# A change to a kernel

A Trainium2 kernel in raw Bass. Each change is traced through the code before it is run; then its result is given, and at the end why.

## The inputs

From the reference program:

~~~python
D_MODEL = 2048
BATCH = 1
SEQ = 512
DEPTH = 1
DEC_BATCH = 1
DEC_SEQ = 64
PAST_LEN = 256
CHUNK = 64
RMS_EPS = 1e-6
ROPE_BASE = 10000.0
MIX_WIDTH = D_MODEL
RET_WIDTH = MIX_WIDTH // 2
RET_HEADS = 8
RET_DV = RET_WIDTH // RET_HEADS
RET_DK = RET_DV
MLSTM_WIDTH = MIX_WIDTH - RET_WIDTH
MLSTM_HEADS = 4
MLSTM_DV = MLSTM_WIDTH // MLSTM_HEADS
MLSTM_DK = MLSTM_DV // 2
IN_SIZES = (RET_HEADS * RET_DK, RET_HEADS * RET_DK, RET_WIDTH, RET_WIDTH,
            MLSTM_HEADS * MLSTM_DK, MLSTM_HEADS * MLSTM_DK, MLSTM_WIDTH, MLSTM_WIDTH,
            MLSTM_HEADS, MLSTM_HEADS)
IN_COLS = sum(IN_SIZES)
PEER_HEADS = 8
PEER_QDIM = 256
N_KEYS = 128
N_EXPERTS = N_KEYS * N_KEYS
PEER_TOPK = 16
EXPERT_BLOCK = 128
PLE_DIM = 256
kernel_name = 'hymba_retention_mlstm_peer_stream_step'
_drawn_inputs = setup_inputs
def setup_inputs(seed: int = 0) -> dict:
    key = jax.random.key(seed)
    ks = jax.random.split(key, 32)
    def nrm(k, shape, scale):
        return scale * jax.random.normal(k, shape, jnp.float32)
    b_gates = jnp.concatenate([
        nrm(ks[10], (DEPTH, MLSTM_HEADS), 0.1),
        jnp.linspace(3.0, 6.0, MLSTM_HEADS, dtype=jnp.float32)[None, :] + nrm(ks[11], (DEPTH, MLSTM_HEADS), 0.1)],
        axis=-1)
    return {
        'x_prompt': nrm(ks[0], (BATCH, SEQ, D_MODEL), 1.0),
        'x_sample': nrm(ks[1], (DEC_BATCH, DEC_SEQ, D_MODEL), 1.0),
        'p_prompt': nrm(ks[2], (DEPTH, BATCH, SEQ, PLE_DIM), 1.0),
        'p_sample': nrm(ks[3], (DEPTH, DEC_BATCH, DEC_SEQ, PLE_DIM), 1.0),
        'state_ret': nrm(ks[4], (DEPTH, DEC_BATCH, RET_HEADS, RET_DK, RET_DV), 1.0),
        'state_mlstm_C': nrm(ks[5], (DEPTH, DEC_BATCH, MLSTM_HEADS, MLSTM_DK, MLSTM_DV), 0.5),
        'state_mlstm_n': nrm(ks[6], (DEPTH, DEC_BATCH, MLSTM_HEADS, MLSTM_DK), 0.5),
        'state_mlstm_m': nrm(ks[7], (DEPTH, DEC_BATCH, MLSTM_HEADS), 1.0),
        'g_mix': 1.0 + nrm(ks[8], (DEPTH, D_MODEL), 0.05),
        'w_in': nrm(ks[9], (DEPTH, D_MODEL, IN_COLS), D_MODEL ** -0.5),
        'b_gates': b_gates,
        'g_ret': 1.0 + nrm(ks[12], (DEPTH, RET_WIDTH), 0.05),
        'g_mlstm': 1.0 + nrm(ks[13], (DEPTH, MLSTM_WIDTH), 0.05),
        'w_out': nrm(ks[14], (DEPTH, MIX_WIDTH, D_MODEL), MIX_WIDTH ** -0.5),
        'g_ffn': 1.0 + nrm(ks[15], (DEPTH, D_MODEL), 0.05),
        'w_peer_q': nrm(ks[16], (DEPTH, D_MODEL, PEER_HEADS * PEER_QDIM), D_MODEL ** -0.5),
        'peer_keys1': nrm(ks[17], (DEPTH, N_KEYS, PEER_QDIM // 2), (PEER_QDIM // 2) ** -0.5),
        'peer_keys2': nrm(ks[18], (DEPTH, N_KEYS, PEER_QDIM // 2), (PEER_QDIM // 2) ** -0.5),
        'peer_u': nrm(ks[19], (DEPTH, N_EXPERTS, D_MODEL), D_MODEL ** -0.5),
        'peer_v': nrm(ks[20], (DEPTH, N_EXPERTS, D_MODEL), 0.5),
        'g_ple': 1.0 + nrm(ks[21], (DEPTH, D_MODEL), 0.05),
        'w_ple_gate': nrm(ks[22], (DEPTH, D_MODEL, D_MODEL), D_MODEL ** -0.5),
        'w_ple_proj': nrm(ks[23], (DEPTH, PLE_DIM, D_MODEL), PLE_DIM ** -0.5),
        'g_final': 1.0 + nrm(ks[24], (D_MODEL,), 0.05),
    }
def setup_inputs(seed=0):
    import zlib
    import numpy as np
    out = dict(_drawn_inputs(seed))
    spreads = {}
    factors = {'g_ple': 6.676}
    for name, (base, spread) in spreads.items():
        noise = np.random.default_rng([zlib.crc32(name.encode()), seed]).standard_normal(out[name].shape)
        drawn = base * np.exp(spread * noise) if base else spread * noise
        out[name] = __import__('jax').numpy.asarray(drawn.astype(out[name].dtype))
    for name, factor in factors.items():
        out[name] = (out[name] * factor).astype(out[name].dtype)
    return out
~~~

## The kernel

This version passes the check below. Parts that the changes do not touch are left out, as marked.

~~~python
# ... lines 1 to 3 stand in the diff
from concourse import mybir
F32 = mybir.dt.float32
U32 = mybir.dt.uint32
ALU = mybir.AluOpType
ACT = mybir.ActivationFunctionType
AX_X = mybir.AxisListType.X
P = 128
D = 2048
KT = D // P
PROMPT, SAMPLE = 512, 64
NB = PROMPT // P + 1
SB = NB - 1
PAST = 256
EPS = 1e-6
RH, RD = 8, 128
MH, MK, MV = 4, 128, 256
# ... lines 20 to 27 left out
GROUPS = [[0], [1, 2], [3, SB]]
MAXB = 2
WQ = 4
KQ = KT // WQ
CG = 512
ZG = ZC // CG
DG = D // CG
G_RV, G_MK, G_MV, G_RG, G_MO = 6, 8, 10, 10, 12
IN_COL = [CG * i for i in range(6)] + [4 * RW + CG * i for i in range(4)] + [3 * RW, 3 * RW + CG] + [6 * RW, 6 * RW + CG]
EH, NKEY, TOPK = 8, 128, 16
HH = 2 * EH
NPICK = EH * TOPK
PAIRS = 4
PP = NPICK // PAIRS
PLE = 256
PK = PLE // P
GRP = 8
DEEP = 4
LAG = 12
ROWS = [NPICK // 2 if t == SB else NPICK for t in range(NB)]
ROW0 = [sum(ROWS[:t]) for t in range(NB)]
# ... lines 49 to 57 stand in the diff
    return in_at(g, ZG) + 1 + CHAIN_AT[g][1] * x
def q_at(g, x):
    return out_at(g, DG) + CHAIN_AT[g][1] * x
# ... lines 61 to 67 stand in the diff
NC = sum(n * w for _, n, w in PAIR_ROWS)
LOWEST = -3.0e38
FAR = 1.0e30
# ... lines 71 to 77 stand in the diff
def constants():
    inv = np.float32(10000.0) ** (-np.arange(HALF, dtype=np.float32) / np.float32(HALF))
    pos = np.concatenate([np.arange(PROMPT), PAST + np.arange(SAMPLE), PAST + np.arange(SAMPLE)]).astype(np.float32)
    ang = (pos[:, None] * inv[None, :]).astype(np.float32)
    rope = np.stack([np.cos(ang), np.sin(ang)], 1).astype(np.float32)
    rope = rope.reshape(NB, P, RD).transpose(1, 0, 2).reshape(P, NB * RD)
    i = np.arange(P)
# ... lines 85 to 91 stand in the diff
        down = np.where(i[:, None] < n, np.exp(-(i[:, None] + 1.0) * LOG_GAMMA[None, :]), 0.0) * RD ** -0.5
        gam += [up, down]
    misc = np.concatenate([far, np.eye(P), keep, fold, iota] + gam + [np.ones((P, 1)), rope], 1)
    return {"c_misc": misc.astype(np.float32)}
class Order:
    def __init__(self, nc, eng, name):
        self.eng, self.sem, self.n = eng, nc.alloc_semaphore(name), 0
    def did(self, ins):
        self.n += 1
        ins.then_inc(self.sem, 1)
    def wait(self):
        self.eng.wait_ge(self.sem, self.n)
class Beside:
    def __init__(self, program):
        self.program, self.at = program, -1e9
# ... lines 107 to 112 left out
    def finish(self):
        self.upto(1e9)
def braid(*programs):
    live = [[-1e9, i, p] for i, p in enumerate(programs)]
    while live:
        first = min(live, key=lambda x: (x[0], x[1]))
        yield first[0]
        try:
            first[0] = max(first[0], next(first[2]))
# ... lines 122 to 142 stand in the diff
    def __init__(self):
        self.use0, self.mm0, self.mm_after = {}, {}, []
        mm = 0
        order = []
        for g, grp in enumerate(GROUPS):
# ... lines 148 to 151 left out
        for what, g, groups, per in order:
# ... lines 153 to 156 left out
    def end(self, what, g):
        groups = ZG if what == "in" else DG
        return self.mm_after[self.use0[what, g] + groups - 1]
# ... lines 160 to 163 left out
        for what, g in [("mix", 0), ("ffn", 0), ("mix", 1), ("ffn", 1), ("ple", 0), ("mix", 2), ("ffn", 2),
                        ("ple", 1), ("ple", 2)]:
# ... lines 166 to 174 left out
    return sum(len(x) for x in GROUPS[:g])
def embed_base(e):
    return sum(len(x) for x in EMBEDS[:e])
# ... lines 178 to 182 left out
def build(nc, a, out):
    with ExitStack() as ctx:
        def sb(name, shape, dt=F32):
            return ctx.enter_context(nc.sbuf_tensor(name, shape, dt))
        def sem(name):
            return nc.alloc_semaphore(name)
        ring = sb("ring", [P, 8, D])
        arena = sb("arena", [P, 2 * D + 10240 + 2 * D])
        cx = sb("cx", [P, D])
        W = sb("W", [P, KT, CG])
        actT = sb("actT", [P, KT, MAXB * P])
        misc = sb("misc", [P, NMISC])
        keysT = sb("keysT", [P, 2 * NKEY])
        eidx = sb("eidx", [P, 4, NPICK], U32)
        gate = sb("gate", [P, 4, NPICK])
# ... lines 198 to 210 left out
        gel = sb("gel", [P, DEEP, GRP])
        wts = sb("wts", [P, DEEP, GRP])
        hss, hms, hrt, hrd = (sb(x, [P, RH + MH]) for x in ("hss", "hms", "hrt", "hrd"))
        dens = sb("dens", [P, 4, MH])
# ... lines 215 to 224 stand in the diff
        def hslot(t):
            at = (0, B0, B0 + D, 0, D)[t]
            return arena[:, at:at + D]
        def z(g, j, c0, c1):
# ... lines 229 to 233 left out
        def eslot(t):
            return (0, 1, 2, 3, 0)[t]
# ... lines 236 to 267 left out
        def q_parts(g):
# ... lines 269 to 272 left out
            sc = arena[:, big:big + HH * n * P].rearrange("p (x t) -> p x t", x=HH)
            big += HH * n * P
            return qT, sc, big, small
        def pick_parts(g):
            _, _, big, small = q_parts(g)
# ... lines 278 to 283 left out
        wp = X[:, 0:2 * D].rearrange("p (k d) -> p k d", k=PK)
        ybuf = X[:, 3 * D:4 * D]
        third = X[:, 2 * D:3 * D].rearrange("p (k t) -> p k t", k=KT)
        pin = ybuf[:, 0:3 * PLE].rearrange("p (b c) -> p b c", b=3)
# ... lines 288 to 293 stand in the diff
        mprev = stat[0:MH, 100:100 + NB]
        kept = stat[0:MH, 106:108]
        fin_at = {}
        for e, ts in enumerate(EMBEDS):
# ... lines 298 to 311 left out
        mm = sem("products")
        z_taken, rg_taken, added, q_taken, scored, s_taken, sc_free = (
# ... lines 314 to 317 left out
        g_mm, g_b, g_tr, g_row, r_dve, r_act, r_mm, r_cols = (
            sem("g_" + x) for x in ("mm", "biased", "turned", "rows", "rdve", "ract", "rmm", "cols"))
        roped, tq, te, ps_r, s_r, po_r, pu_r, su, o_c, sq_r, ms_r, rt_r, rd_r, or_n = (
            sem("r_" + x) for x in ("roped", "turned", "te", "scores", "masked", "out", "upd", "s_new", "out_c", "sq",
                                    "mean", "root", "inv", "normed"))
        tm, te_m, mxb, qh, th, te_h, wk, dwx, dwe, ps_m, s_m, po_m, pu_a, pu_b, cu_a, cu, sq_m, ms_m, rt_m, rd_m, om_c = (
            sem("l_" + x) for x in ("turned", "te", "max_bcast", "qhat", "turned_h", "te_h", "wkey", "dw_x", "dw", "scores",
                                    "masked", "out", "upd_a", "upd_b", "c_new_a", "c_new", "sq", "mean", "root", "inv", "out_c"))
        sgd, ob_r, ob_m, pt_r, pt_m, mc_r, mc_m = (
# ... lines 327 to 334 stand in the diff
            sem("e_" + x) for x in ("p_in", "wp_in", "p_turned", "p_copied", "sigmoid", "proj", "scaled", "added"))
        gf_in, f_sq, f_ms, f_rt, f_rs, y_ready, y_out = (
            sem("y_" + x) for x in ("gain_in", "squared", "mean", "rooted", "inverted", "ready", "out"))
        dve_o, act_o = Order(nc, nc.vector, "dve_order"), Order(nc, nc.scalar, "act_order")
        def load_w(sp, w, what, g, after_first=None):
            wv = w.rearrange("(k p) c -> p k c", p=P)
            for i in range(ZG if what == "in" else DG):
                U = prod.use0[what, g] + i
                c0 = IN_COL[i] if what == "in" else i * CG
# ... lines 344 to 383 left out
        def sp_embed(sp, e):
            ts, n, base = EMBEDS[e], len(EMBEDS[e]), embed_base(e)
            if e == 0:
# ... lines 387 to 394 stand in the diff
                if t < SB:
                    sp.dma_start(pin[:, j, :], a["p_prompt"][0, 0, t * P:(t + 1) * P, :]).then_inc(p_in, 16)
                else:
                    for c in range(2):
                        sp.dma_start(pin[c * SAMPLE:(c + 1) * SAMPLE, j, :], a["p_sample"][0, 0]).then_inc(p_in, 16)
# ... lines 400 to 403 left out
            load_w(sp, a["w_ple_gate"][0], "ple", e)
# ... lines 405 to 410 stand in the diff
            sp_chain(sp, 0)
# ... lines 412 to 417 stand in the diff
            sp.wait_ge(c_out, 16 * 2 + 32)
            sp.wait_ge(n_out, 32)
            sp.wait_ge(m_out, 32)
            sp.wait_ge(y_out, 16 * NB)
# ... lines 422 to 447 stand in the diff
                ins = pe.transpose(bank(dst_bank)[:, x * P:(x + 1) * P], src[:, k * P:(k + 1) * P], ident)
            ins.then_inc(n_tr, 1)
        def act_turned(act, what, g, q, j, n, gain, src_bank):
            act.wait_ge(n_tr, counts.quarter0[what, g] + q * n + j + 1)
# ... lines 452 to 462 left out
        def pe_product(pe, what, g, n, lhs, room, at, side=None, after=None):
# ... lines 464 to 677 left out
        def pe_scores(pe, g):
# ... lines 679 to 692 left out
            for i in range(DG):
                U = prod.use0["q", g] + i
                for q in range(WQ):
# ... lines 696 to 700 left out
                    for c in range(4):
# ... lines 702 to 707 left out
                        if q == WQ - 1:
                            ins.then_inc(mm, 1)
                    if q < WQ - 1:
                        ins.then_inc(used[q], 1)
                    if i == 0 and q == 1:
                        pe_h_turn(pe, g, DG - 1)
# ... lines 714 to 719 stand in the diff
                pe.wait_ge(q_taken, (2 + e) * HH)
                pe.wait_ge(s_taken, (2 + e) * HH)
            if e:
                pe.wait_ge(e_sig, DG * base)
                pe.wait_ge(e_mul, DG * base)
            pe.wait_ge(p_in, 16 * (base + n + (1 if ts[-1] == SB else 0)))
            for k in range(PK):
                for j in range(n):
# ... lines 728 to 734 stand in the diff
                ins.then_inc(f_mm, 1)
# ... lines 736 to 765 left out
        def tensor(pe):
# ... lines 767 to 775 left out
            for g in range(len(GROUPS)):
                if g == 1:
                    pe.wait_ge(q_taken, HH)
                    pe.wait_ge(s_taken, HH)
                if g == 2:
                    pe_embed(pe, 0)
                    pe.wait_ge(e_sig, DG)
                    pe.wait_ge(e_mul, DG)
# ... lines 784 to 789 stand in the diff
            yield at(x)
            act.activation(junk, src, ACT.Square, accum_out=ncol(i, 0)).then_inc(n_sq, 1)
# ... lines 792 to 794 left out
        def act_in(act, g):
            grp, n, b0 = GROUPS[g], len(GROUPS[g]), blocks_before(g)
# ... lines 797 to 961 left out
        def act_sample_states(act):
            for f in range(2):
                yield in_at(2, 7.5 + f)
                act.wait_ge(s_out, 32 + 16 * (f + 1))
                act.dma_start(v_S(2)[:, 4 * f:4 * f + 4, :], a["state_ret"][0, 0, 4 * f:4 * f + 4].rearrange("h k v -> k h v")).then_inc(sS_in, 16)
            yield in_at(2, G_RG + 0.25 + 2.2)
            act.wait_ge(c_out, 16 * 3)
            act.dma_start(v_C(2), a["state_mlstm_C"][0, 0].rearrange("h k v -> k h v")).then_inc(sC_in, 16)
        def act_mixed(act, g):
# ... lines 971 to 987 left out
            for half in (1, 2):
                for j, t in enumerate(grp):
# ... lines 990 to 992 left out
                    act.wait_ge(pt_m, 2 * b0 + (half - 1) * n + j + 1)
                    turned_tiles(j, t, RH + 4 * (half - 1), (2, 6)[j] + half - 1, mc_m)
        def act_scores(act, g):
            grp, n, b0 = GROUPS[g], len(GROUPS[g]), blocks_before(g)
            fresh = n * P - (SAMPLE if SB in grp else 0)
            qT, sc, _, _ = q_parts(g)
            parts = pick_parts(g)
            junk = X[:, 8192:10240]
# ... lines 1001 to 1010 stand in the diff
            def scores():
                for q in range(DG):
                    yield out_at(g, q + 1.6) if q < DG - 1 else q_at(g, 0.55)
                    turned(q)
                    if q == DG - 1:
                        act.wait_ge(added, DG * (b0 + n))
                        for j, t in enumerate(grp):
                            if j:
                                act.wait_ge(n_sq, counts.stat["ffn", g, j])
                            yield from act_rs(act, counts.stat["ffn", g, j], hslot(t), junk, lambda x: q_at(g, x), 0.6 + 0.1 * j)
                for i in range(DG):
                    done = HH * g + 4 * i
                    yield q_at(g, i + 1)
                    for c in range(4):
                        act.wait_ge(mm, prod.mm0["q", g] + 4 * i + (c | 1) + 1)
                        if i:
                            act.wait_ge(scored, done - 4 + c + 1)
                        src = bank(2 * (i % 2) + c // 2)[:, c % 2 * MAXB * P:c % 2 * MAXB * P + fresh]
                        if SB in grp:
                            act.copy(qT[:, c, fresh:n * P], src[:, fresh - SAMPLE:fresh])
                        act.copy(qT[:, c, 0:fresh], src).then_inc(q_taken, 1)
                    yield q_at(g, i + 1.4)
                    if i == 0:
                        act.wait_ge(n_rs, counts.stat["ffn", g, n - 1] + 1)
                    for c in range(4):
                        x = done + c
                        act.wait_ge(scored, done + (c | 1) + 1)
                        for j in range(n):
                            at = c % 2 * MAXB * P + j * P
# ... lines 1040 to 1049 stand in the diff
                return embed_at(e, x)
            yield at(0)
            if e < 2:
                for t in GROUPS[e + 1]:
                    act.wait_ge(picked[t], PAIRS)
            act.wait_ge(n_sq, counts.stat["ple", e, 0])
# ... lines 1056 to 1062 stand in the diff
                    act_turned(act, "ple", e, q, j, n, 2, q if ts[-1] == SB else (q * n + j) % 6)
            for j, t in enumerate(ts):
# ... lines 1065 to 1102 left out
        def act_finals(act):
            yield in_at(2, 4)
            act.wait_ge(r_dve, 3 * 3)
            with nc.allow_non_contiguous_dma(reason="four numbers"):
                act.dma_start(out["m_prompt"][0].rearrange("o h -> h o"), kept[:, 0:1]).then_inc(m_out, 16)
                act.dma_start(out["m_sample"][0].rearrange("o h -> h o"), kept[:, 1:2]).then_inc(m_out, 16)
# ... lines 1109 to 1122 left out
        def scalar(act):
# ... lines 1124 to 1137 left out
            act.copy(gT[:, :, :].rearrange("p i k -> p (i k)"), bank(7)[:, 0:4 * KT]).then_inc(g_c, 1)
            act.wait_ge(g_c, 1)
            act.wait_ge(k_t, 1)
# ... lines 1141 to 1147 stand in the diff
                return in_at(g, x)
            for j, t in enumerate(grp):
# ... lines 1150 to 1153 left out
                dve.tensor_scalar(rsg[:, j, :], misc[:, gam:gam + 2 * RH], rs_of("mix", g, j), None, ALU.mult).then_inc(rsg_r, 1)
# ... lines 1155 to 1161 left out
        def dve_rows(dve, g):
            grp, n, b0 = GROUPS[g], len(GROUPS[g]), blocks_before(g)
# ... lines 1164 to 1397 left out
        def sixteen(dve, vals, idx, src, spare):
            o = dve_o
            o.did(dve.max(vals[:, 0:8], src))
            o.wait()
            o.did(dve.max_index(idx[:, 0:8], vals[:, 0:8], src))
            o.did(dve.match_replace(spare, vals[:, 0:8], src, LOWEST))
            o.wait()
            o.did(dve.max(vals[:, 8:16], spare))
            o.wait()
            return dve.max_index(idx[:, 8:16], vals[:, 8:16], spare)
        def dve_picks(dve, g):
            grp, n, b0 = GROUPS[g], len(GROUPS[g]), blocks_before(g)
            o = dve_o
            _, sc, _, _ = q_parts(g)
            parts = pick_parts(g)
            def split(name, **dims):
                return parts[name].rearrange("p (a b) -> p a b", **dims)
            sc2, cand2, hot = parts["sc2"], parts["cand2"], split("hot", a=TOPK)
            top, topi, ti = split("top", a=4), split("topi", a=4).bitcast(U32), split("ti", a=4)
# ... lines 1417 to 1491 stand in the diff
                return embed_at(e, x)
            if ts[-1] == SB:
# ... lines 1494 to 1496 left out
                dve.tensor_copy(hslot(SB), psum[:, 4:8, :].rearrange("p b c -> p (b c)")).then_inc(folded, 1)
            for j in range(n):
                yield from dve_rs(dve, counts.stat["ple", e, j], at, 2.22 + 0.5 * j)
            for i in range(DG):
                for j, t in enumerate(ts):
# ... lines 1502 to 1508 left out
                    hc = hslot(t)[:, i * CG:(i + 1) * CG]
# ... lines 1510 to 1524 left out
        def dve_gather(dve):
            last = 0
            for what, x in gather_order():
                if what == "c":
# ... lines 1529 to 1533 left out
                    dve.scalar_tensor_tensor(out=cx[:, :], in0=hslot(x), scalar=ncol(i, 3), in1=cx[:, :],
                                             op0=ALU.mult, op1=ALU.mult).then_inc(c_ready, 1)
                    dve.wait_ge(c_ready, x + 1)
                    if x == SB:
# ... lines 1538 to 1549 stand in the diff
                    dve.tensor_tensor_reduce(row, row, cx[:, :], 1.0, 0.0, ALU.mult, ALU.add,
                                             dots[:, n % DEEP, c:c + 1]).then_inc(u_used, 1)
                else:
                    yield last + 0.5
                    if c == 0:
                        dve.wait_ge(gelud, n + 1)
# ... lines 1556 to 1570 stand in the diff
            block.scalar(scalar)
# ... lines 1572 to 1593 left out
~~~

## The check

Each version is built for the chip and then run in the instruction-level simulator with its race detector on. The run must end, and the outputs must be finite and agree with the reference within bounds. A version can fail by a data race, a semaphore race, a deadlock, NaN or inf, wrong values, a read of memory that it has not written, or a refusal by the build. The simulator fills memory that was never written with NaN and refuses most reads of bytes that still belong to an earlier tile.

## Change 1, to the kernel above

~~~diff
--- before.py
+++ after.py
@@ -1,3 +1,4 @@
+from collections import Counter, deque
 from contextlib import ExitStack
 import numpy as np
 import concourse.bass as bass
@@ -49,9 +50,19 @@
 NROWS = sum(ROWS)
 EMBEDS = [[0], [1, 2, 3], [SB]]
 HALF = RD // 2
-CHAIN_AT = {0: (-89, 4.0), 1: (12, 4.7), 2: (190, 6.3)}
-EMBED_AT = {0: (170, 1.2), 1: (525, 1.3), 2: (700, 1.0)}
-PICK_STEP = {1: 7.2, 2: 21.5}
+DENSE = [1, 2]
+TOKENS = len(DENSE) * P
+BATCH = 4
+NBATCH = TOKENS // BATCH
+VT = 4
+NVG = NKEY // VT
+CHUNK = 8
+WIDE = (144, 384)
+CHAIN_AT = {0: (-89, 4.0), 1: (12, 4.7), 2: (172, 8.2)}
+EMBED_AT = {0: (143, 1.7), 1: (556, 0.55), 2: (700, 1.0)}
+PICK_STEP = {1: 4.0, 2: 9.0}
+BUILD_AT = (398, 0.36)
+DENSE_AT = (425, 4.05)
 def in_at(g, x):
     return CHAIN_AT[g][0] + 5 + CHAIN_AT[g][1] * x
 def out_at(g, x):
@@ -61,7 +72,16 @@
 def pick_at(g, i, j, x):
     if g == 0:
         return q_at(0, 1.5 + x) if i == 0 else 11 * (i - 1) + 11 * x
-    return q_at(g, 1.5) + PICK_STEP[g] * (2 * i + j + x)
+    return q_at(g, 1.5) + PICK_STEP[g] * (pick_turns(g).index((i, j)) + x)
+def pick_turns(g):
+    n = len(GROUPS[g])
+    if g == 2:
+        return [(i, j) for j in range(n) for i in range(PAIRS)]
+    return [(i, j) for i in range(PAIRS) for j in range(n)]
+def build_at(x):
+    return BUILD_AT[0] + BUILD_AT[1] * x
+def dense_at(x):
+    return DENSE_AT[0] + DENSE_AT[1] * x
 def embed_at(e, x):
     return EMBED_AT[e][0] + EMBED_AT[e][1] * x
 PAIR_ROWS = [(0, 1, 16), (1, 1, 8), (2, 1, 5), (3, 1, 4), (4, 1, 3), (5, 3, 2), (8, 8, 1)]
@@ -71,7 +91,7 @@
 LOG_GAMMA = np.log(1.0 - 2.0 ** (-5.0 - np.arange(RH)))
 M_FAR, M_ID, M_KEEP, M_FOLD = 0, P, 2 * P, 3 * P
 M_IOTA = 4 * P
-M_GAM = M_IOTA + NC
+M_GAM = M_IOTA + P
 M_ONE = M_GAM + 2 * 2 * RH
 M_ROPE = M_ONE + 1
 NMISC = M_ROPE + NB * RD
@@ -85,7 +105,7 @@
     far = np.where(i[:, None] <= i[None, :], 0.0, FAR)
     keep = (i[:, None] <= i[None, :]).astype(float)
     fold = (i[:, None] % SAMPLE == i[None, :] % SAMPLE).astype(float)
-    iota = np.broadcast_to(np.arange(NC), (P, NC))
+    iota = np.broadcast_to(np.arange(P), (P, P))
     gam = []
     for n in (P, SAMPLE):
         up = np.exp((i[:, None] + 1.0) * LOG_GAMMA[None, :])
@@ -122,21 +142,35 @@
         except StopIteration:
             live = [x for x in live if x is not first]
 def gather_order():
-    v = 0
+    later = deque()
     for t in range(NB):
-        if t:
-            for _ in range(3):
-                yield "v", v
-                v += 1
+        for _ in range(3):
+            if later and later[0][0] == "v":
+                yield later.popleft()
         yield "c", t
         for u in range(ROW0[t], ROW0[t] + ROWS[t]):
             yield "u", u
-            if u + 1 - v > LAG:
-                yield "v", v
-                v += 1
-    while v < NROWS:
-        yield "v", v
-        v += 1
+            if t not in DENSE:
+                later.append(("v", u))
+            elif u % GRP == GRP - 1:
+                later.append(("w", u // GRP))
+            if later:
+                what, x = later[0]
+                if u >= (x if what == "v" else x * GRP) + LAG:
+                    yield later.popleft()
+    yield from later
+def ring_plan():
+    plan, last, arrivals = {}, {}, Counter()
+    for what, x in gather_order():
+        if what in "uv":
+            wide = what == "u" and WIDE[0] <= x < WIDE[1]
+            slot = x % 8 if wide else x % 4 + (4 if what == "v" else 0)
+            arrivals[slot] += 1
+            plan[what, x] = (slot, arrivals[slot], last.get(slot))
+            last[slot] = (what, x)
+    return plan
+def v_rows(x):
+    return sum(max(0, min(x, ROW0[t] + ROWS[t]) - ROW0[t]) for t in range(NB) if t not in DENSE)
 def block_of(row):
     return max(t for t in range(NB) if ROW0[t] <= row)
 class Products:
@@ -215,10 +249,12 @@
         psum = ctx.enter_context(nc.psum_tensor("psum", [P, 8, 512], F32))
         s_keep = nc.dram_tensor("s_scratch", (P, RW), F32, kind="Internal").ap()
         c_keep = nc.dram_tensor("c_scratch", (P, MW), F32, kind="Internal").ap()
+        a_keep = nc.dram_tensor("a_scratch", (TOKENS, NKEY * NKEY), F32, kind="Internal").ap()
+        plan = ring_plan()
         def bank(n, width=512):
             return psum[:, n, 0:width]
         far, ident, keep, fold = (misc[:, x:x + P] for x in (M_FAR, M_ID, M_KEEP, M_FOLD))
-        iota, one = misc[:, M_IOTA:M_IOTA + NC], misc[:, M_ONE:M_ONE + 1]
+        iota, iota_p, one = misc[:, M_IOTA:M_IOTA + NC], misc[:, M_IOTA:M_IOTA + P], misc[:, M_ONE:M_ONE + 1]
         X0 = 2 * D
         X = arena[:, X0:X0 + 10240]
         B0 = X0 + 10240
@@ -288,6 +324,24 @@
         pT = X[:, 8192:8192 + 3 * PLE].rearrange("p (k t) -> p k t", k=PK)
         def gfin(e):
             return X[:, 0:D] if len(EMBEDS[e]) == 3 else X[:, 2 * D:3 * D]
+        Wf = W[:, :, :].rearrange("p k c -> p (k c)")
+        first_u, second_u = (Wf[:, x:x + TOKENS].bitcast(U32) for x in (0, TOKENS))
+        first_f, second_f = Wf[:, 2 * TOKENS:3 * TOKENS], Wf[:, 3 * TOKENS:4 * TOKENS]
+        indexT, weightT = Wf[:, 4 * TOKENS:6 * TOKENS], Wf[:, 6 * TOKENS:7 * TOKENS]
+        def hot1(b):
+            return Wf[:, 2048 + b % 2 * 512:2560 + b % 2 * 512].rearrange("p (t i) -> p t i", t=BATCH)
+        def hot2(b):
+            return Wf[:, 3072 + b % 2 * 512:3584 + b % 2 * 512].rearrange("p (t i) -> p t i", t=BATCH)
+        def a_stage(b):
+            return Wf[:, 4096 + b % 4 * 512:4608 + b % 4 * 512]
+        def v_tiles(m):
+            return (X[:, 0:VT * D] if m % 2 == 0 else Wf).rearrange("p (x d) -> p x d", x=VT)
+        def a_chunk(c):
+            at = actT[:, :, :].rearrange("p k t -> p (k t)")
+            return at[:, c % 2 * 2048:(c % 2 + 1) * 2048].rearrange("p (b e) -> p b e", b=len(DENSE))
+        def a_turned(m):
+            at = 8192 + m % 2 * 1024
+            return X[:, at:at + 1024].rearrange("p (b x t) -> p b x t", b=len(DENSE), x=VT)
         sig = X[:, 9216:10240].rearrange("p (i c) -> p i c", i=2)
         grows, krows = ring[0:KT, 0, 0:4 * P], ring[:, 1, 0:2 * P]
         prod, counts = Products(), Counts()
@@ -327,8 +381,11 @@
             sem("b_" + x) for x in ("sig_r", "obuf_r", "obuf_m", "turned_r", "turned_m", "copied_r", "copied_m"))
         exq, exd = sem("exp_ready"), sem("exp_done")
         picked = [sem(f"picked{t}") for t in range(NB)]
-        u_in = [sem(f"u_in{i}") for i in range(4)]
-        v_in = [sem(f"v_in{i}") for i in range(4)]
+        ring_in = [sem(f"ring_in{i}") for i in range(8)]
+        split, index_t, index_c, hots, a_mm, a_c, a_out, at_tr, at_c, d_done, d_add = (
+            sem("d_" + x) for x in ("split", "index_turned", "index_copied", "hots", "a_mm", "a_copied", "a_out", "a_turned",
+                                    "a_turned_copied", "product", "added"))
+        chunk_in, tiles_in = [sem("d_chunk0"), sem("d_chunk1")], [sem("d_tiles0"), sem("d_tiles1")]
         u_used, v_used, gelud, weighted, g_in, c_ready, zeroed, folded, f_mm = (
             sem("x_" + x) for x in ("u_used", "v_used", "gelu", "weighted", "gain_in", "c_ready", "zeroed", "folded", "fold_mm"))
         p_in, wp_in, p_t, p_c, e_sig, e_proj, e_mul, e_add = (
@@ -387,8 +444,7 @@
                 sp.wait_ge(picked[1], PAIRS)
                 sp.wait_ge(picked[2], PAIRS)
             elif e == 1:
-                sp.wait_ge(picked[3], PAIRS)
-                sp.wait_ge(picked[SB], PAIRS)
+                sp.wait_ge(d_done, 4 * NVG)
             else:
                 sp.wait_ge(y_out, 16 * base)
             for j, t in enumerate(ts):
@@ -405,6 +461,27 @@
             if n == 3:
                 sp.wait_ge(e_proj, DG * (base + n))
                 load_final(sp, e)
+        def sp_dense(sp):
+            for b in range(NBATCH):
+                sp.wait_ge(a_c, b + 1)
+                sp.dma_start(a_keep[b * BATCH:(b + 1) * BATCH, :].rearrange("t (i k) -> i t k", i=NKEY),
+                             a_stage(b).rearrange("p (t k) -> p t k", t=BATCH)).then_inc(a_out, 16)
+            sp.wait_ge(picked[3], PAIRS)
+            sp.wait_ge(picked[SB], PAIRS)
+            sp.wait_ge(a_out, 16 * NBATCH)
+            for m in range(NVG):
+                if m * VT % CHUNK == 0:
+                    c = m * VT // CHUNK
+                    if c >= 2:
+                        sp.wait_ge(at_tr, (c - 1) * CHUNK // VT)
+                    for b in range(len(DENSE)):
+                        sp.dma_start(a_chunk(c)[:, b, :], a_keep[b * P:(b + 1) * P, c * CHUNK * NKEY:(c + 1) * CHUNK * NKEY]
+                                     ).then_inc(chunk_in[c % 2], 16)
+                if m >= 2:
+                    sp.wait_ge(d_done, 4 * (m - 1))
+                for x in range(VT):
+                    e0 = (m * VT + x) * NKEY
+                    sp.dma_start(v_tiles(m)[:, x, :], a["peer_v"][0, e0:e0 + NKEY, :]).then_inc(tiles_in[m % 2], 16)
         def load_final(sp, e):
             sp.dma_start(gfin(e), a["g_final"].rearrange("(o d) -> o d", o=1).to_broadcast([P, D])).then_inc(gf_in, 16)
         def sync(sp):
@@ -412,6 +489,7 @@
             sp_chain(sp, 1)
             sp_embed(sp, 0)
             sp_chain(sp, 2)
+            sp_dense(sp)
             sp_embed(sp, 1)
             sp_embed(sp, 2)
             sp.wait_ge(s_out, 16 * 2 + 32 + 32)
@@ -422,26 +500,25 @@
         off = bass.IndirectOffsetOnAxis
         def gpsimd(pool):
             for what, x in gather_order():
-                if what == "c":
+                if what in "cw":
                     continue
                 t = block_of(x)
                 r = x - ROW0[t]
                 ix = eidx[:, eslot(t), r:r + 1]
+                slot, _, last = plan[what, x]
                 if what == "u":
                     if t < SB and r % PP == 0:
                         pool.wait_ge(picked[t], r // PP + 1)
                     elif r == 0:
                         pool.wait_ge(picked[t], PAIRS)
-                    if x >= 4:
-                        pool.wait_ge(u_used, x - 3)
-                    else:
+                    if x < 4:
                         pool.wait_ge(k_c, 1)
                         pool.wait_ge(g_c, 1)
-                    pool.indirect_dma_start(ring[:, x % 4, :], None, a["peer_u"][0], off(ix, 0)).then_inc(u_in[x % 4], 16)
-                else:
-                    if x >= 4:
-                        pool.wait_ge(v_used, x - 3)
-                    pool.indirect_dma_start(ring[:, 4 + x % 4, :], None, a["peer_v"][0], off(ix, 0)).then_inc(v_in[x % 4], 16)
+                if last and last[0] == "u":
+                    pool.wait_ge(u_used, last[1] + 1)
+                elif last:
+                    pool.wait_ge(v_used, v_rows(last[1]) + 1)
+                pool.indirect_dma_start(ring[:, slot, :], None, a["peer_u" if what == "u" else "peer_v"][0], off(ix, 0)).then_inc(ring_in[slot], 16)
         def pe_turn(pe, what, g, q, j, n, src, dst_bank):
             for x in range(4):
                 k = 4 * q + x
@@ -714,6 +791,55 @@
                     if i and q == 0:
                         score(i - 1)
             score(DG - 1)
+        def pe_build(pe):
+            pe.wait_ge(q_taken, 3 * HH)
+            pe.wait_ge(s_taken, 3 * HH)
+            pe.wait_ge(split, 1)
+            for f, src in enumerate((first_f, second_f)):
+                for b in range(len(DENSE)):
+                    at = f * TOKENS + b * P
+                    pe.transpose(bank(6)[:, at:at + P], src[:, b * P:(b + 1) * P], ident)
+            for b, t in enumerate(DENSE):
+                ins = pe.transpose(bank(7)[:, b * P:(b + 1) * P], gate[:, eslot(t), :], ident)
+            ins.then_inc(index_t, 1)
+            for b in range(NBATCH):
+                pe.wait_ge(hots, b + 1)
+                if b >= 4:
+                    pe.wait_ge(a_c, b - 3)
+                for x in range(BATCH):
+                    ins = pe.matmul(bank(b % 4)[:, x * P:(x + 1) * P], hot1(b)[:, x, :], hot2(b)[:, x, :], start=True, stop=True)
+                ins.then_inc(a_mm, 1)
+        def pe_dense(pe):
+            def turn(m):
+                c = m * VT // CHUNK
+                pe.wait_ge(chunk_in[c % 2], 16 * len(DENSE) * (c // 2 + 1))
+                if m:
+                    pe.wait_ge(at_c, m)
+                else:
+                    pe.wait_ge(index_c, 1)
+                for b in range(len(DENSE)):
+                    for x in range(VT):
+                        k = m * VT % CHUNK + x
+                        ins = pe.transpose(bank(6 + b)[:, x * P:(x + 1) * P], a_chunk(c)[:, b, k * NKEY:(k + 1) * NKEY], ident)
+                ins.then_inc(at_tr, 1)
+            pe.wait_ge(a_c, NBATCH)
+            turn(0)
+            for m in range(NVG):
+                if m + 1 < NVG:
+                    turn(m + 1)
+                pe.wait_ge(at_c, m + 1)
+                for i in range(4):
+                    at = 4 * m + i
+                    if at >= 3:
+                        pe.wait_ge(d_add, at - 2)
+                    for half in range(2):
+                        c0 = (i % 2 * 2 + half) * 512
+                        for x in range(VT):
+                            if i == 0 and half == 0:
+                                pe.wait_ge(tiles_in[m % 2], 16 * (VT * (m // 2) + x + 1))
+                            ins = pe.matmul(bank(at % 3 * 2 + half), a_turned(m)[:, i // 2, x, :], v_tiles(m)[:, x, c0:c0 + 512],
+                                            start=(x == 0), stop=(x == VT - 1))
+                    ins.then_inc(d_done, 1)
         def pe_embed(pe, e):
             ts, n, base = EMBEDS[e], len(EMBEDS[e]), embed_base(e)
             if e < 2:
@@ -728,7 +854,9 @@
                     ins = pe.transpose(bank(6 + k)[:, j * P:(j + 1) * P], pin[:, j, k * P:(k + 1) * P], ident)
             ins.then_inc(p_t, 1)
             pe.wait_ge(p_c, e + 1)
-            pe.wait_ge(v_used, ROW0[ts[-1]] + ROWS[ts[-1]])
+            if 1 in ts:
+                pe.wait_ge(d_add, 4 * NVG)
+            pe.wait_ge(v_used, v_rows(ROW0[ts[-1]] + ROWS[ts[-1]]))
             if ts[-1] == SB:
                 for q in range(4):
                     ins = pe.matmul(bank(4 + q), fold, hslot(SB)[:, q * 512:(q + 1) * 512], start=True, stop=True)
@@ -784,6 +912,8 @@
                 pe_in(pe, g)
                 pe_out(pe, g)
                 pe_scores(pe, g)
+            pe_build(pe)
+            pe_dense(pe)
             for e in range(1, len(EMBEDS)):
                 pe_embed(pe, e)
         def act_rs(act, i, src, junk, at, x):
@@ -1001,10 +1131,10 @@
             def turned(q):
                 for j in range(n):
                     act_turned(act, "ffn", g, q, j, n, 1, (2, 6)[q % 2] + j)
-            def exps(i):
-                for j in range(n):
+            def exps():
+                for at, (i, j) in enumerate(pick_turns(g)):
                     yield pick_at(g, i, j, 0.62)
-                    x = PAIRS * b0 + i * n + j
+                    x = PAIRS * b0 + at
                     s = parts[f"sm{x % 2}"]
                     act.wait_ge(exq, x + 1)
                     act.activation(s, s, ACT.Exp).then_inc(exd, 1)
@@ -1040,10 +1170,25 @@
                             ins = act.activation(sc[:, 4 * i + c, j * P:(j + 1) * P], bank(4 + 2 * (i % 2) + c // 2)[:, at:at + P], ACT.Identity,
                                                  scale=rs_of("ffn", g, j))
                         ins.then_inc(s_taken, 1)
-            def all_exps():
-                for i in range(PAIRS):
-                    yield from exps(i)
-            yield from braid(scores(), all_exps())
+            yield from braid(scores(), exps())
+        def act_build(act):
+            yield build_at(-1)
+            act.wait_ge(index_t, 1)
+            act.copy(indexT, bank(6))
+            act.copy(weightT, bank(7)[:, 0:TOKENS]).then_inc(index_c, 1)
+            for b in range(NBATCH):
+                yield build_at(b + 1.2)
+                act.wait_ge(a_mm, b + 1)
+                if b >= 4:
+                    act.wait_ge(a_out, 16 * (b - 3))
+                act.copy(a_stage(b), bank(b % 4)).then_inc(a_c, 1)
+        def act_dense(act):
+            for m in range(NVG):
+                yield dense_at(m - 1 + 0.3)
+                act.wait_ge(at_tr, m + 1)
+                if m >= 2:
+                    act.wait_ge(d_done, 4 * (m - 1))
+                act.copy(a_turned(m).rearrange("p b x t -> p b (x t)"), psum[:, 6:8, :]).then_inc(at_c, 1)
         def act_embed(act, e):
             ts, n, base = EMBEDS[e], len(EMBEDS[e]), embed_base(e)
             def at(x):
@@ -1056,7 +1201,9 @@
             act.wait_ge(p_t, e + 1)
             act.copy(pT[:, :, 0:n * P], psum[:, 6:8, 0:n * P]).then_inc(p_c, 1)
             if ts[-1] != SB:
-                act.wait_ge(v_used, ROW0[ts[-1]] + ROWS[ts[-1]])
+                if 1 in ts:
+                    act.wait_ge(d_add, 4 * NVG)
+                act.wait_ge(v_used, v_rows(ROW0[ts[-1]] + ROWS[ts[-1]]))
             for q in range(4):
                 for j in range(n):
                     yield at(1 + 0.3 * q)
@@ -1141,7 +1288,7 @@
             act.copy(keysT[:, :], bank(6)[:, 0:2 * P]).then_inc(k_c, 1)
             act.wait_ge(misc_in, 16)
             Beside(braid(act_rows_gelu(act), act_chain(act, 0), act_chain(act, 1), act_embed(act, 0), act_chain(act, 2),
-                         act_sample_states(act), act_finals(act), act_embed(act, 1), act_embed(act, 2))).finish()
+                         act_sample_states(act), act_finals(act), act_build(act), act_dense(act), act_embed(act, 1), act_embed(act, 2))).finish()
         def dve_in(dve, g):
             grp, n, b0 = GROUPS[g], len(GROUPS[g]), blocks_before(g)
             def at(x):
@@ -1417,75 +1564,114 @@
             cand, cidx = split("cand", a=2), split("cidx", a=2)
             best, besti, ef = split("best", a=2), split("besti", a=2).bitcast(U32), parts["ef"]
             bestf, sums = parts["bestf"], parts["sums"]
-            for i in range(PAIRS):
-                for j, t in enumerate(grp):
-                    x = PAIRS * b0 + i * n + j
-                    sm = split(f"sm{x % 2}", a=2)
-                    for c in range(4):
-                        yield pick_at(g, i, j, 0.08 * c)
-                        o.wait()
-                        dve.wait_ge(s_taken, HH * g + 4 * i + c + 1)
-                        o.did(sixteen(dve, top[:, c, :], topi[:, c, :], sc[:, 4 * i + c, j * P:(j + 1) * P], sc2))
-                    yield pick_at(g, i, j, 0.32)
-                    tb = top.rearrange("p (h t) k -> p h t k", t=2)
+            for at, (i, j) in enumerate(pick_turns(g)):
+                t, x = grp[j], PAIRS * b0 + at
+                sm = split(f"sm{x % 2}", a=2)
+                for c in range(4):
+                    yield pick_at(g, i, j, 0.08 * c)
                     o.wait()
-                    o.did(dve.tensor_copy(ti, topi))
+                    dve.wait_ge(s_taken, HH * g + 4 * i + c + 1)
+                    o.did(sixteen(dve, top[:, c, :], topi[:, c, :], sc[:, 4 * i + c, j * P:(j + 1) * P], sc2))
+                yield pick_at(g, i, j, 0.32)
+                tb = top.rearrange("p (h t) k -> p h t k", t=2)
+                o.wait()
+                o.did(dve.tensor_copy(ti, topi))
+                o.wait()
+                ib = ti.rearrange("p (h t) k -> p h t k", t=2)
+                o.did(dve.tensor_scalar(ib[:, :, 0, :], ib[:, :, 0, :], float(NKEY), None, ALU.mult))
+                o.wait()
+                for src, dst in ((tb, cand), (ib, cidx)):
+                    c0 = 0
+                    for r0, rows_, w in PAIR_ROWS:
+                        if rows_ == 1:
+                            oo = dst[:, :, c0:c0 + w]
+                            y1 = src[:, :, 0, r0:r0 + 1].to_broadcast([P, 2, w])
+                            y2 = src[:, :, 1, 0:w]
+                        else:
+                            oo = dst[:, :, c0:c0 + rows_ * w].rearrange("p h (n w) -> p h n w", n=rows_)
+                            y1 = src[:, :, 0, r0:r0 + rows_].rearrange("p h (n o) -> p h n o", o=1).to_broadcast([P, 2, rows_, w])
+                            y2 = src[:, :, 1, 0:w].rearrange("p h (o w) -> p h o w", o=1).to_broadcast([P, 2, rows_, w])
+                        o.did(dve.tensor_tensor(oo, y1, y2, ALU.add))
+                        c0 += rows_ * w
+                    yield pick_at(g, i, j, 0.4)
+                for e in range(2):
                     o.wait()
-                    ib = ti.rearrange("p (h t) k -> p h t k", t=2)
-                    o.did(dve.tensor_scalar(ib[:, :, 0, :], ib[:, :, 0, :], float(NKEY), None, ALU.mult))
+                    o.did(sixteen(dve, best[:, e, :], besti[:, e, :], cand[:, e, :], cand2))
+                    yield pick_at(g, i, j, 0.48 + 0.06 * e)
+                o.wait()
+                if x >= 2:
+                    dve.wait_ge(exd, x - 1)
+                dve.tensor_tensor(sm, best, best[:, :, 0:1].to_broadcast([P, 2, TOPK]), ALU.subtract).then_inc(exq, 1)
+                o.did(dve.tensor_copy(bestf, parts["besti"].bitcast(U32)))
+                for e in range(2):
+                    yield pick_at(g, i, j, 0.65 + 0.12 * e)
                     o.wait()
-                    for src, dst in ((tb, cand), (ib, cidx)):
-                        c0 = 0
-                        for r0, rows_, w in PAIR_ROWS:
-                            if rows_ == 1:
-                                oo = dst[:, :, c0:c0 + w]
-                                y1 = src[:, :, 0, r0:r0 + 1].to_broadcast([P, 2, w])
-                                y2 = src[:, :, 1, 0:w]
-                            else:
-                                oo = dst[:, :, c0:c0 + rows_ * w].rearrange("p h (n w) -> p h n w", n=rows_)
-                                y1 = src[:, :, 0, r0:r0 + rows_].rearrange("p h (n o) -> p h n o", o=1).to_broadcast([P, 2, rows_, w])
-                                y2 = src[:, :, 1, 0:w].rearrange("p h (o w) -> p h o w", o=1).to_broadcast([P, 2, rows_, w])
-                            o.did(dve.tensor_tensor(oo, y1, y2, ALU.add))
-                            c0 += rows_ * w
-                        yield pick_at(g, i, j, 0.4)
-                    for e in range(2):
-                        o.wait()
-                        o.did(sixteen(dve, best[:, e, :], besti[:, e, :], cand[:, e, :], cand2))
-                        yield pick_at(g, i, j, 0.48 + 0.06 * e)
+                    bf = bestf[:, e * TOPK:(e + 1) * TOPK].rearrange("p (k o) -> p k o", o=1)
+                    io = iota.rearrange("p (o c) -> p o c", o=1)
+                    o.did(dve.tensor_tensor(hot, bf.to_broadcast([P, TOPK, NC]), io.to_broadcast([P, TOPK, NC]), ALU.is_equal))
                     o.wait()
-                    if x >= 2:
-                        dve.wait_ge(exd, x - 1)
-                    dve.tensor_tensor(sm, best, best[:, :, 0:1].to_broadcast([P, 2, TOPK]), ALU.subtract).then_inc(exq, 1)
-                    o.did(dve.tensor_copy(bestf, parts["besti"].bitcast(U32)))
-                    for e in range(2):
-                        yield pick_at(g, i, j, 0.65 + 0.12 * e)
-                        o.wait()
-                        bf = bestf[:, e * TOPK:(e + 1) * TOPK].rearrange("p (k o) -> p k o", o=1)
-                        io = iota.rearrange("p (o c) -> p o c", o=1)
-                        o.did(dve.tensor_tensor(hot, bf.to_broadcast([P, TOPK, NC]), io.to_broadcast([P, TOPK, NC]), ALU.is_equal))
-                        o.wait()
-                        o.did(dve.tensor_tensor(hot, hot, cidx[:, e:e + 1, :].to_broadcast([P, TOPK, NC]), ALU.mult))
-                        o.wait()
-                        o.did(dve.tensor_reduce(ef[:, e * TOPK:(e + 1) * TOPK], hot, AX_X, ALU.add))
-                    yield pick_at(g, i, j, 0.9)
+                    o.did(dve.tensor_tensor(hot, hot, cidx[:, e:e + 1, :].to_broadcast([P, TOPK, NC]), ALU.mult))
                     o.wait()
-                    es = eslot(t)
-                    mine = slice(i * PP, (i + 1) * PP)
-                    o.did(dve.tensor_copy(eidx[:, es, mine], ef))
-                    dve.wait_ge(exd, x + 1)
-                    o.did(dve.tensor_reduce(sums[:, 0:2], sm, AX_X, ALU.add))
+                    o.did(dve.tensor_reduce(ef[:, e * TOPK:(e + 1) * TOPK], hot, AX_X, ALU.add))
+                yield pick_at(g, i, j, 0.9)
+                o.wait()
+                es = eslot(t)
+                mine = slice(i * PP, (i + 1) * PP)
+                o.did(dve.tensor_copy(eidx[:, es, mine], ef))
+                dve.wait_ge(exd, x + 1)
+                o.did(dve.tensor_reduce(sums[:, 0:2], sm, AX_X, ALU.add))
+                o.wait()
+                o.did(dve.reciprocal(sums[:, 2:4], sums[:, 0:2]))
+                o.wait()
+                ins = dve.tensor_tensor(gate[:, es, mine].rearrange("p (h k) -> p h k", k=TOPK), sm,
+                                        sums[:, 2:4].rearrange("p (h o) -> p h o", o=1).to_broadcast([P, 2, TOPK]), ALU.mult)
+                if t == SB and i == PAIRS - 1:
+                    o.did(ins)
                     o.wait()
-                    o.did(dve.reciprocal(sums[:, 2:4], sums[:, 0:2]))
+                    o.did(dve.tensor_copy(eidx[SAMPLE:P, es, 0:NPICK // 2], eidx[SAMPLE:P, es, NPICK // 2:]))
                     o.wait()
-                    ins = dve.tensor_tensor(gate[:, es, mine].rearrange("p (h k) -> p h k", k=TOPK), sm,
-                                            sums[:, 2:4].rearrange("p (h o) -> p h o", o=1).to_broadcast([P, 2, TOPK]), ALU.mult)
-                    if t == SB and i == PAIRS - 1:
-                        o.did(ins)
-                        o.wait()
-                        o.did(dve.tensor_copy(eidx[SAMPLE:P, es, 0:NPICK // 2], eidx[SAMPLE:P, es, NPICK // 2:]))
-                        o.wait()
-                        ins = dve.tensor_copy(gate[SAMPLE:P, es, 0:NPICK // 2], gate[SAMPLE:P, es, NPICK // 2:])
-                    ins.then_inc(picked[t], 1)
+                    ins = dve.tensor_copy(gate[SAMPLE:P, es, 0:NPICK // 2], gate[SAMPLE:P, es, NPICK // 2:])
+                ins.then_inc(picked[t], 1)
+        def dve_build(dve):
+            o = dve_o
+            yield build_at(-2)
+            dve.wait_ge(mm, prod.end("q", 2))
+            dve.wait_ge(weighted, (ROW0[DENSE[-1]] + ROWS[DENSE[-1]]) // GRP)
+            o.wait()
+            for b, t in enumerate(DENSE):
+                o.did(dve.tensor_scalar(first_u[:, b * P:(b + 1) * P], eidx[:, eslot(t), :], 7, None, ALU.logical_shift_right))
+                o.did(dve.tensor_scalar(second_u[:, b * P:(b + 1) * P], eidx[:, eslot(t), :], NKEY - 1, None, ALU.bitwise_and))
+            o.wait()
+            o.did(dve.tensor_copy(first_f, first_u))
+            dve.tensor_copy(second_f, second_u).then_inc(split, 1)
+            for b in range(NBATCH):
+                yield build_at(b)
+                if b == 0:
+                    dve.wait_ge(index_c, 1)
+                if b >= 2:
+                    dve.wait_ge(a_mm, b - 1)
+                ts = slice(b * BATCH, (b + 1) * BATCH)
+                o.did(dve.tensor_tensor(hot1(b), iota_p.rearrange("p (o i) -> p o i", o=1).to_broadcast([P, BATCH, P]),
+                                        indexT[:, ts].rearrange("p (t o) -> p t o", o=1).to_broadcast([P, BATCH, P]), ALU.is_equal))
+                for x in range(BATCH):
+                    t = b * BATCH + x
+                    ins = dve.tensor_scalar(hot2(b)[:, x, :], iota_p, indexT[:, TOKENS + t:TOKENS + t + 1], weightT[:, t:t + 1],
+                                            ALU.is_equal, ALU.mult)
+                ins.then_inc(hots, 1)
+        def dve_dense(dve):
+            dve_waited = False
+            for m in range(NVG):
+                for i in range(4):
+                    yield dense_at(m + 0.25 * (i + 1))
+                    at = 4 * m + i
+                    if not dve_waited:
+                        dve.wait_ge(added, DG * NB)
+                        dve_waited = True
+                    dve.wait_ge(d_done, at + 1)
+                    if m:
+                        dve.wait_ge(d_add, at - 3)
+                    hc = hslot(DENSE[i // 2])[:, i % 2 * 1024:(i % 2 + 1) * 1024].rearrange("p (b c) -> p b c", b=2)
+                    dve.tensor_tensor(hc, psum[:, at % 3 * 2:at % 3 * 2 + 2, :], hc, ALU.add).then_inc(d_add, 1)
         def dve_embed(dve, e):
             ts, n, base = EMBEDS[e], len(EMBEDS[e]), embed_base(e)
             def at(x):
@@ -1538,12 +1724,20 @@
                         dve.memset(hslot(x)[SAMPLE:P, :], 0.0).then_inc(zeroed, 1)
                         dve.wait_ge(zeroed, 1)
                     continue
+                if what == "w":
+                    t = block_of(x * GRP)
+                    yield last + 0.5
+                    dve.wait_ge(gelud, x + 1)
+                    mine = gate[:, eslot(t), x * GRP - ROW0[t]:(x + 1) * GRP - ROW0[t]]
+                    dve.tensor_tensor(mine, gel[:, x % DEEP, :], mine, ALU.mult).then_inc(weighted, 1)
+                    continue
                 t = block_of(x)
-                n, c, slot = x // GRP, x % GRP, x % 4
+                n, c = x // GRP, x % GRP
+                slot, arrival, _ = plan[what, x]
                 if what == "u":
                     last = x
                     yield x
-                    dve.wait_ge(u_in[slot], 16 * (x // 4 + 1))
+                    dve.wait_ge(ring_in[slot], 16 * arrival)
                     if c == 0 and n >= DEEP:
                         dve.wait_ge(gelud, n - DEEP + 1)
                     row = ring[:, slot, :]
@@ -1556,15 +1750,15 @@
                         dve.tensor_tensor(wts[:, n % DEEP, :], gel[:, n % DEEP, :], gate[:, eslot(t), x - ROW0[t]:x - ROW0[t] + GRP],
                                           ALU.mult).then_inc(weighted, 1)
                         dve.wait_ge(weighted, n + 1)
-                    dve.wait_ge(v_in[slot], 16 * (x // 4 + 1))
-                    if x:
-                        dve.wait_ge(v_used, x)
-                    dve.scalar_tensor_tensor(out=hslot(t), in0=ring[:, 4 + slot, :], scalar=wts[:, n % DEEP, c:c + 1],
+                    dve.wait_ge(ring_in[slot], 16 * arrival)
+                    if v_rows(x):
+                        dve.wait_ge(v_used, v_rows(x))
+                    dve.scalar_tensor_tensor(out=hslot(t), in0=ring[:, slot, :], scalar=wts[:, n % DEEP, c:c + 1],
                                              in1=hslot(t), op0=ALU.mult, op1=ALU.add).then_inc(v_used, 1)
         def vector(dve):
             dve.wait_ge(misc_in, 16)
             Beside(braid(dve_gather(dve), dve_chain(dve, 0), dve_chain(dve, 1), dve_embed(dve, 0), dve_chain(dve, 2),
-                         dve_embed(dve, 1), dve_embed(dve, 2))).finish()
+                         dve_build(dve), dve_dense(dve), dve_embed(dve, 1), dve_embed(dve, 2))).finish()
         with nc.Block() as block:
             block.sync(sync)
             block.tensor(tensor)
~~~

### Trace

1. Hunks in order.
- Constants: `DENSE=[1,2]`, TOKENS 256, NBATCH 64, NVG 32; new schedule numbers; pick order per group (`pick_turns`).
- `misc`: iota widens from NC=50 to 128 columns.
- `gather_order` drops "v" for blocks 1 and 2 and adds "w"; `ring_plan` maps ring slots; `v_rows` counts the remaining v rows.
- New DRAM `a_keep`; views on W, X and actT; semaphores `ring_in`, `d_*`, `chunk_in`, `tiles_in`.
- SP: `sp_dense`. Pool: planned slots. PE: `pe_build`, `pe_dense`, embed waits. ACT: reordered exps, build, dense. DVE: picks reordered, build, dense, "w".

2. Are the W views disjoint? first/second occupy 0:512 and 512:1024, indexT 1024:1536, weightT 1536:1792, hot1 2048:3072, hot2 3072:4096, a_stage 4096:6144, all within 8192. `dve.wait_ge(mm, prod.end("q", 2))` ends the old reads of W. Odd `v_tiles` covers all of W, but its loads follow `sp.wait_ge(a_out, 16 * NBATCH)`, a full count that implies every a_c, a_mm and hots. Closed.

3. Ring. For u 144..383 the slot is x%8, otherwise x%4, with v at 4+x%4. A reused slot waits for its previous user: `u_used, last[1] + 1` or `v_used, v_rows(last[1]) + 1`. DVE consumes in the same order, so those counts name the right row. `ring_in[slot]` waits 16*arrival, with one DMA in flight per slot. Final v_rows(576) = 128+128+64 = 320, which is what embed 2 waits for. Closed.

4. Does `weighted` stay in group order? The deque is FIFO over u, so groups rise by one. w47 needs u >= 376+12 = 388 and is emitted at 388.5. `dve_build` starts at 398-0.72 = 397.28 and waits 384/8 = 48. The increment precedes the wait in the DVE stream, so there is no self-deadlock.

5. Picks. Group 2 runs `(i,j)` block by block: q_at(2,·) starts near 325.6, turns start near 337.9 with step 9 (taking ZG=14). Turn 3 starts near 364.9; ACT's scores for i=3 are placed near 361.7, after exps turn 2 near 361.5, which needs only i=2 scores placed near 353.5. The exq/exd counts follow the same enumeration on both engines. No cycle appears.

6. Build values. `>>7` and `&127` are exact in bit mode, and the float copies are exact below 16384. Transposes give indexT[pick, token]. The product hot1ᵀ·hot2 is A[i1,i2] with the weight in hot2; `"t (i k) -> i t k"` stores it at expert i1*128+i2. `gate` holds gelu times gate, written by "w" before `split`. Values agree.

7. Build rotation. b=4 takes bank 0: PE waits a_c>=1, so batch 0 is copied. hot buffers at b=2 wait a_mm>=1. a_stage at b=4: ACT executes `act.wait_ge(a_out, 16 * (b - 3))`, i.e. 16, then rewrites stage 0. Which increments make 16? SP issues each batch after only `sp.wait_ge(a_c, b + 1)`, so the stores of batches 0, 1, 2 and 3 may all be in flight, every one adding to the same `a_out`. The Trainium skill's DMA page says a DMA's sixteen increments come from engines finishing independently, that completion is not FIFO per issuing engine, and that two in-flight DMAs on one semaphore can fill an intermediate count. Thus engines already through batches 0 and 1 can supply 16 while one engine still reads stage 0. Nothing printed separates the stores: a_c comes from ACT's copy, not from an earlier store. At b=5 the wait is 32 with batches 1 to 4 possible; at b=63 it is 960 with 59..62 possible. This wait can be met by different increments.

8. Dense loads. m=0: SP issues four tile DMAs back to back with `.then_inc(tiles_in[m % 2], 16)`. PE waits `16 * (VT * (m // 2) + x + 1)` inside the x loop: 16, then 32, 48, 64. With x=0 waiting for 16 while four DMAs are in flight, the count can be made of pieces of tiles 0 to 3, and the x=0 matmul may read `v_tiles(0)[:, 0, 0:512]` before it has landed. Only 64 is a full count. Middle m=16: waits 528, 544, 560, 576, with the same gap in the first three. Last m=31 is alike on tiles_in[1]. Unlike ring_in, this is one semaphore for four slots with intermediate waits.

9. chunk_in: chunk c raises 32, PE waits 32*(c//2+1), and chunk c+2 issues only after `at_tr` shows chunk c turned. That wait is a full count, so it is sound. The two DMAs land in separate b halves of actT.

10. Dense rotation. Banks at%3*2 and +1 reuse waits d_add at-2, freeing product at-3. Banks 6 and 7 are gated by at_c m. a_turned reuse waits d_done 4*(m-1). SP at m=4 waits at_tr 2, then d_done 12, while PE's turn(4) at m=3 needs only chunk 2, issued ahead of that d_done wait. No cycle. Adds into hslot wait d_add at-3 for the same columns.

11. X and embed. v_tiles(0) over X[0:8192] follows picked[3] and picked[SB]; a_turned at 8192:10240 follows the same picks through chunk_in. Embed 1 loads after d_done 128, and PE and ACT wait d_add 128 before reading blocks 1 and 2. Operands: the DVE add has one PSUM input, and hot2's two pointer scalars are both fp32. The extra 78 misc columns are 312 bytes; the space total cannot be formed, because allocations are left out.

12. Weighing. Ring, picks, values and deadlock checks hold. Two semaphores, `a_out` and `tiles_in`, have intermediate waits over several unordered DMAs; `a_out` at batch 4 is met first, then `tiles_in` at m=0. Whether the detector credits one SP queue with in-order completion is not shown; by the skill's ordering rule it may not be assumed. The forecast is a semaphore race, with a pass as the alternative.

Verdict before the run: it fails with a semaphore race (chance of passing: 42 in 100).

### Result

The version failed with a semaphore race.

~~~text
SemaphoreRace: Activation (I-9010) waits for semaphore $213 d_a_out >= 16, which can be met by SP (I-639) (incremented it to 16) and also by SP (I-645) (incremented it to 64): on hardware the wait may pass after either.
~~~

## Trying a fix

Step 7 found this fault. `d_a_out` reaches 16 at I-639 and 64 at I-645 because four stores share it, while Activation I-9010 needs store 0 alone. A repair needs one semaphore per stage slot. Step 8 names the same slip in `tiles_in`; one wait for the full count there needs no further semaphore.

~~~diff
--- before.py
+++ after.py
@@ -383,6 +383,7 @@
         picked = [sem(f"picked{t}") for t in range(NB)]
         ring_in = [sem(f"ring_in{i}") for i in range(8)]
-        split, index_t, index_c, hots, a_mm, a_c, a_out, at_tr, at_c, d_done, d_add = (
-            sem("d_" + x) for x in ("split", "index_turned", "index_copied", "hots", "a_mm", "a_copied", "a_out", "a_turned",
+        a_out = [sem(f"d_a_out{i}") for i in range(4)]
+        split, index_t, index_c, hots, a_mm, a_c, at_tr, at_c, d_done, d_add = (
+            sem("d_" + x) for x in ("split", "index_turned", "index_copied", "hots", "a_mm", "a_copied", "a_turned",
                                     "a_turned_copied", "product", "added"))
         chunk_in, tiles_in = [sem("d_chunk0"), sem("d_chunk1")], [sem("d_tiles0"), sem("d_tiles1")]
@@ -466,8 +467,9 @@
                 sp.wait_ge(a_c, b + 1)
                 sp.dma_start(a_keep[b * BATCH:(b + 1) * BATCH, :].rearrange("t (i k) -> i t k", i=NKEY),
-                             a_stage(b).rearrange("p (t k) -> p t k", t=BATCH)).then_inc(a_out, 16)
+                             a_stage(b).rearrange("p (t k) -> p t k", t=BATCH)).then_inc(a_out[b % 4], 16)
             sp.wait_ge(picked[3], PAIRS)
             sp.wait_ge(picked[SB], PAIRS)
-            sp.wait_ge(a_out, 16 * NBATCH)
+            for done in a_out:
+                sp.wait_ge(done, 16 * (NBATCH // 4))
             for m in range(NVG):
                 if m * VT % CHUNK == 0:
@@ -835,7 +837,7 @@
                     for half in range(2):
                         c0 = (i % 2 * 2 + half) * 512
+                        if i == 0 and half == 0:
+                            pe.wait_ge(tiles_in[m % 2], 16 * VT * (m // 2 + 1))
                         for x in range(VT):
-                            if i == 0 and half == 0:
-                                pe.wait_ge(tiles_in[m % 2], 16 * (VT * (m // 2) + x + 1))
                             ins = pe.matmul(bank(at % 3 * 2 + half), a_turned(m)[:, i // 2, x, :], v_tiles(m)[:, x, c0:c0 + 512],
                                             start=(x == 0), stop=(x == VT - 1))
@@ -1181,5 +1183,5 @@
                 act.wait_ge(a_mm, b + 1)
                 if b >= 4:
-                    act.wait_ge(a_out, 16 * (b - 3))
+                    act.wait_ge(a_out[b % 4], 16 * (b // 4))
                 act.copy(a_stage(b), bank(b % 4)).then_inc(a_c, 1)
         def act_dense(act):
~~~

Store b+4 waits for the copy that follows ACT's wait for store b, so each stage semaphore has one DMA outstanding; the last waits are 256 each. Tile loads of m+2 wait for products of m, hence follow PE's full-count wait. The patch adds three semaphores: with $213 and the allocations printed after it, an ascending numbering would stay just below 256. Left-out allocations or a hidden later race are the remaining risks, so a pass is likelier than not. Chance of passing: 74 in 100.

The patched version passed the check.

The pass confirms both hunks together on the check; the patched version was not run on a chip. It cures the `a_out` race and keeps four stages in rotation. The `tiles_in` hunk was not tested alone, and gives up starting on tile 0 while tiles 1 to 3 load. In the cause, "four stores share it" is short: all `NBATCH = 64` share it, four can be in flight. "A repair needs one semaphore per stage slot" is too strict: a wait on SP for each store's full count before it issues the next would also order the increments, but would leave only one store in flight. The semaphore total is a guess at left-out allocations.

## Why change 1 failed

The rule is in the message and in the Trainium skill's DMA page: two DMAs in flight on one semaphore can fill a count before the earlier has landed. A chip could thus let ACT rewrite stage 0 while batch 0 is still being read.

Before the change these stores did not exist, and the gather ring gave every slot its own semaphore, `u_in[x % 4]` or `v_in[x % 4]`.

The trace in hindsight. The forecast was right. Step 7 decided it.

The result settles step 12's open doubt for this wait: the detector does not take the increments of these stores of one SP queue on `a_out` as ordered. Step 8's second fault, the partial `tiles_in` waits, is absent from the patched version, which waits for the full group; no run shows that fault alone being refused. Step 5 rested on left-out constants, as it marked with "taking ZG=14", and step 11 left the space total unformed; the patched version keeps those lines and passes, so neither the schedule nor the space fails the check.

To carry over. When DMAs share one semaphore, check for each wait whether a DMA that the wait does not count can raise the semaphore without being ordered after the wait or after the increments that the wait counts; if one can, the count does not tell which DMA has finished.
